# A change to a kernel

A Trainium2 kernel in Tile. Each change is traced through the code before it is run; then its result is given, and at the end why.

## The inputs

From the reference program:

~~~python
D_MODEL = 1024
BATCH = 1
SEQ = 256
DEPTH = 2
D_FF = 2816
N_EVEN = (DEPTH + 1) // 2
N_ODD = DEPTH // 2
N_ADA = 9
EPS = 1e-6
NEG_INF = -1e30
Q_BLOCK = 128
CONV_WIDTH = 512
CONV_GROUPS = 8
CONV_TAPS = 3
MLA_HEADS = 8
MLA_NOPE = 64
MLA_ROPE = 32
MLA_V = 64
Q_LORA = 256
KV_LORA = 128
ROPE_THETA = 10000.0
HY_IN = 3 * CONV_WIDTH + Q_LORA + KV_LORA + MLA_ROPE
HY_MIX = CONV_WIDTH + MLA_HEADS * MLA_V
NSA_HEADS = 16
NSA_KV_HEADS = 2
NSA_GROUP = NSA_HEADS // NSA_KV_HEADS
NSA_DK = 64
CMP_BLOCK = 32
CMP_STRIDE = 16
CMP_HID = 128
SLC_BLOCK = 64
N_SEL = 8
WINDOW = 512
FORCE_SCORE = 1e4
NSA_KV_W = 2 * NSA_KV_HEADS * NSA_DK
NSA_IN = NSA_HEADS * NSA_DK + 3 * NSA_KV_W + 3 * NSA_HEADS
N_MIXERS = 2
CONV_WIDTH_2 = 31
N_HEADS = 8
HEAD_DIM = 64
QK_WIDTH = N_HEADS * 2 * HEAD_DIM
V_WIDTH = N_HEADS * 2 * HEAD_DIM
RMS_EPS = 1e-6
SUBLN_EPS = 1e-5
LN_EPS = 1e-5
N_CONV_LAYERS = (DEPTH + 1) // 2
N_ATTN_LAYERS = DEPTH // 2
_drawn_inputs = setup_inputs
def setup_inputs(seed=0):
    out = dict(first_inputs(seed))
    for name, value in second_inputs(seed + 1).items():
        if name != "x":
            out[name + "_2"] = value
    return out
def setup_inputs(seed=0):
    import zlib
    import numpy as np
    out = dict(_drawn_inputs(seed))
    spreads = {}
    factors = {'norm_g': 3.615,
     'hy_q_norm': 8.0,
     'hy_kv_norm': 8.0,
     'nsa_cmp_pe': 21.264,
     'nsa_gate_b': 23.262,
     'attn_lambda_q1_2': 6.694,
     'attn_lambda_q2_2': 3.944,
     'conv_b_pw1_2': 2.667,
     'conv_ln_b_2': 2.809}
    for name, (base, spread) in spreads.items():
        noise = np.random.default_rng([zlib.crc32(name.encode()), seed]).standard_normal(out[name].shape)
        drawn = base * np.exp(spread * noise) if base else spread * noise
        out[name] = __import__('jax').numpy.asarray(drawn.astype(out[name].dtype))
    for name, factor in factors.items():
        out[name] = (out[name] * factor).astype(out[name].dtype)
    return out
~~~

## The kernel

This version passes the check below. Parts that the changes do not touch are left out, as marked.

~~~python
import math
from contextlib import ExitStack
import numpy as np
import concourse.bass as bass
import concourse.tile as tile
from concourse import mybir
from concourse.masks import make_identity
from concourse._compat import with_exitstack
F32 = mybir.dt.float32
F32R = mybir.dt.float32r
BF16 = mybir.dt.bfloat16
I32 = mybir.dt.int32
AF = mybir.ActivationFunctionType
ALU = mybir.AluOpType
AX = mybir.AxisListType
P = 128
D = 1024
KB = 8
DFF = 2816
NT = 2
SEQ = 256
NEG = -1.0e30
RSQRT_SEED = 0x5F3759DF
TWO_PI = 2.0 * math.pi
# ... lines 25 to 31 stand in the diff
        m, e = math.frexp(v)
        q = math.ldexp(round(math.ldexp(m, bits)), e - bits)
        parts.append(q)
# ... lines 35 to 38 left out
def kernel_body(ctx: ExitStack, tc: tile.TileContext, A, out, first=0, count=12):
# ... lines 40 to 48 left out
    def stile(shape, dt, tag, bufs):
        return (ada_pool if tag in ("aa", "ar") else sb).tile(shape, dt, tag=tag, name=nm(tag), bufs=bufs)
    def mtile(shape, dt, tag, bufs):
        return pools[-1].tile(shape, dt, tag=tag, name=nm(tag), bufs=bufs)
# ... lines 53 to 56 left out
        return stile([P, 4, P], F32R, "ht", 8)
    def gt(shape=(P, 4, P), dt=F32R):
# ... lines 59 to 62 left out
        return pp.tile([P, 512], F32, tag=tag, name=nm("ps" + tag), bufs=bufs)
    def abank():
        return psum("a", 4)
    def bank():
        return psum("s", 2)
    def tbank():
        return psum("t", 2)
    ident = const([P, P], F32, "ident")
    make_identity(nc, ident)
    identb = const([P, P], BF16, "identb")
    nc.vector.tensor_copy(identb, ident)
    ones = const([P, P], F32, "ones")
# ... lines 75 to 83 left out
    def bcast_row(dst, vec):
        n = vec.shape[-1]
# ... lines 86 to 93 stand in the diff
        nc.vector.tensor_scalar(y.bitcast(I32), v.bitcast(I32), -0.5, RSQRT_SEED, op0=ALU.mult, op1=ALU.add)
        nv = temp("rn")
        nc.vector.tensor_scalar(nv, v, -0.5, None, op0=ALU.mult)
        a = temp("ra")
        for _ in range(iters):
# ... lines 99 to 101 left out
            else:
                nc.vector.tensor_tensor(a, y, nv, op=ALU.mult)
                nc.vector.tensor_tensor(a, a, y, op=ALU.mult)
                nc.vector.scalar_tensor_tensor(y, a, 1.5, y, op0=ALU.add, op1=ALU.mult)
# ... lines 106 to 112 stand in the diff
        nc.vector.scalar_tensor_tensor(v, ss[:, 1:2], 1.0 / n, v, op0=ALU.mult, op1=ALU.add)
        return rsqrt_cols(v, 1)
    def transpose_bank(srcs, rows=P):
        ps = tbank()
        for i, s in enumerate(srcs):
            n = s.shape[-1]
            nc.tensor.transpose(ps[:n, i * P : i * P + rows], s, ident[:rows, :rows])
# ... lines 120 to 129 stand in the diff
            raw = stile([P, D], F32, "raw", NRAW)
            if extra:
                hi = mtile([P, D], F32R, "xh", NX)
                lo = mtile([P, D], F32R, "xl", NX)
            else:
                hi = stile([P, D], F32R, "wh", NW)
                lo = stile([P, D], F32R, "wl", NW)
            off = 0
            for ap, k in aps:
# ... lines 139 to 145 stand in the diff
    def blocks(w, r0, nb, c0, ncol, extra=False):
        per = max(1, D // ncol)
        res = []
        for b in range(0, nb, per):
            k = min(per, nb - b)
            src = w[r0 + b * P : r0 + (b + k) * P, c0 : c0 + ncol].rearrange("(k p) c -> p k c", p=P)
            res.append(Half([(src, k)], k, ncol, extra))
        return res
    def pair_blocks(wa, ca, wb, cb, nb, ncol):
        res = []
        for b in range(0, nb, 2):
            aps = [(w_[b * P : (b + 2) * P, c_ : c_ + ncol].rearrange("(k p) c -> p k c", p=P), 2)
                   for w_, c_ in ((wa, ca), (wb, cb))]
            res.append(Half(aps, 4, ncol))
        return res
    def mm3(ps, xh, xl, wh, wl, start, stop):
        nc.tensor.matmul(ps, xh, wh, start=start, stop=False, skip_group_check=True)
# ... lines 163 to 170 stand in the diff
        def settle(self, t):
            f = self.pending.pop(t, None)
            if f:
                f()
        def _tile(self, key):
            if key not in self.tiles:
                self.tiles[key] = (self.new(), self.new())
            return self.tiles[key]
        def write4(self, t, h, ps, eng=None):
            if not self.both:
                hi, lo = self._tile((t, h))
                f = "p a b -> p (a b)"
                split(ps, hi.rearrange(f), lo.rearrange(f), eng)
            else:
                for j in range(2):
                    hi, lo = self._tile((2 * h + j,))
                    hv = hi.rearrange("p a b -> p (a b)").rearrange("p (k s) -> p k s", k=2)
                    lv = lo.rearrange("p a b -> p (a b)").rearrange("p (k s) -> p k s", k=2)
                    split(
                        ps[:, j * 256 : (j + 1) * 256].rearrange("p (k s) -> p k s", k=2),
                        hv[:, :, t * P : (t + 1) * P],
                        lv[:, :, t * P : (t + 1) * P],
                        eng,
                    )
        def stat(self, t, kb):
            self.settle(t)
            if not self.both:
                hi, lo = self._tile((t, kb // 4))
                return hi[:, kb % 4, :], lo[:, kb % 4, :]
            hi, lo = self._tile((kb // 2,))
            o = 2 * (kb % 2) + t
            return hi[:, o, :], lo[:, o, :]
        def mov(self, kb):
            for t in range(NT):
                self.settle(t)
            hi, lo = self._tile((kb // 2,))
# ... lines 207 to 213 stand in the diff
            for t in ts:
# ... lines 215 to 220 stand in the diff
    def hsl(h):
        return slice(512 * h, 512 * (h + 1))
# ... lines 223 to 236 stand in the diff
                ps = transpose_bank([xn[h][:, i * P : (i + 1) * P] for i in range(4)])
                m = stile([P, 512], F32, "pm", 2)
                for i in range(4):
                    b = 4 * h + i
                    sl = slice(i * P, (i + 1) * P)
                    if h == 0:
                        nc.vector.tensor_scalar(
                            m[:, sl], ps[:, sl], s1[:, b : b + 1],
                            None if sh is None else sh[:, b : b + 1],
                            op0=ALU.mult, **({} if sh is None else {"op1": ALU.add}))
                    else:
                        nc.scalar.activation(
# ... lines 249 to 254 stand in the diff
    nc.sync.dma_start(crow, A["c"][0].rearrange("(k p) -> k p", p=P))
    psc = transpose_bank([crow], rows=KB)
    nc.scalar.activation(ccol, psc[:, :KB], AF.Silu)
    onesr = const([P, P], F32R, "onesr")
    nc.vector.tensor_copy(onesr, ones)
    def load_T(dst, rows_ap, new=None):
# ... lines 261 to 270 left out
    def pump(n):
        for _ in range(min(n, len(queue))):
            queue.pop(0)[1]()
    def drain(key):
# ... lines 275 to 277 left out
    def mod_load(l, idx, u):
        raw = stile([P, D], F32, "raw", NRAW)
        nc.sync.dma_start(raw, A["ada_w"][l][u * P : (u + 1) * P, idx * D : (idx + 1) * D])
        return raw
# ... lines 282 to 295 stand in the diff
        mods[l, idx] = col
    def sum_row(l, idx, a):
        r = row()
        for h in range(2):
            hi = stile([P, 512], F32R, "ar", 2)
            lo = stile([P, 512], F32R, "ar", 2)
            split(a[:, hsl(h)], hi, lo)
            ps = tbank()
            nc.tensor.matmul(ps, onesr, hi, start=True, stop=False)
            nc.tensor.matmul(ps, onesr, lo, start=False, stop=True)
            nc.scalar.activation(r[:, hsl(h)], ps, AF.Copy, scale=1.0 if idx == 5 else 0.5)
        mods[l, idx] = r
    def mod_row(l, idx):
        st = {}
        def part(u):
# ... lines 311 to 316 left out
            if u == 0 and idx % 3 != 2:
                nc.vector.tensor_scalar(a, raw, ccol[:, 0:1], None, op0=ALU.mult)
                return
            nc.vector.scalar_tensor_tensor(a, raw, ccol[:, u : u + 1], a, op0=ALU.mult, op1=ALU.add)
# ... lines 321 to 327 stand in the diff
        for i in idxs:
            a = mtile([P, D], F32, "fac", 2)
            sums.append(a)
            for u in range(KB):
# ... lines 332 to 342 left out
                    cols = load_cols()
# ... lines 344 to 353 stand in the diff
    def load_first():
# ... lines 355 to 367 left out
    def ffn(xT, wa, wb, w2, ca, cb, npump):
        accs = [[abank(), abank()] for _ in range(NT)]
# ... lines 370 to 372 left out
        def w2_mm(c, hs, t, k0=0):
            for i, h_ in enumerate(hs):
                xh, xl = gts[c].stat(t, k0 + i)
# ... lines 376 to 385 stand in the diff
            hi, lo = gts[c]._tile((t, 0))
            f = "p a b -> p (a b)"
            split(ps[:, :n], hi.rearrange(f)[:, :n], lo.rearrange(f)[:, :n])
        for c in range(nch):
# ... lines 390 to 392 left out
            if c == 0:
                ha = blocks(wa, 0, KB, ca + f0, n)
                hb = blocks(wb, 0, KB, cb + f0, n)
                for t in range(NT):
                    xT.settle(t)
                for t in range(NT):
# ... lines 399 to 405 stand in the diff
                    hs = blocks(w_, 0, KB, c_ + f0, n)
                    pump(npump)
                    ps = []
                    for t in range(NT):
                        ps.append(bank())
# ... lines 411 to 417 stand in the diff
                ps = [bank() for _ in range(NT)]
                for i, h_ in enumerate(hs):
                    for t in range(NT):
                        for j in range(2):
                            xh, xl = xT.stat(t, 2 * i + j)
                            for s in range(2):
# ... lines 424 to 430 stand in the diff
                continue
            hs = blocks(w2, chunks[c - 1][0], chunks[c - 1][1] // P, 0, D, True)
            pump(npump)
# ... lines 434 to 439 left out
            else:
# ... lines 441 to 443 left out
                for t in range(NT):
                    w2_mm(c - 1, hs, t)
                    w2_mm(c, last, t)
                    yield t, accs[t]
    def post_gate(t, ps, g, last=True):
        for h in range(2):
# ... lines 450 to 456 stand in the diff
            squares(f[h], ss[:, h : h + 1])
        rstd = rstd_of(ss, D, 1e-6)
        for h in range(2):
            tmp = stile([P, 512], F32, "tmp", 2)
# ... lines 461 to 467 stand in the diff
            xh = x[t][:, hsl(h)]
            nc.vector.scalar_tensor_tensor(xh, xh, rstd[:, 0:1], g[:, hsl(h)], op0=ALU.mult, op1=ALU.mult)
            sum_x(t, h)
    def bc(ap, n):
        return ap.unsqueeze(2).to_broadcast([ap.shape[0], ap.shape[1], n])
    def mid(ap, n):
        return ap.unsqueeze(1).to_broadcast([ap.shape[0], n, ap.shape[1]])
    def mov3(ps, h_, i, cb, mov, start, stop):
        wh, wl = (a[:, i, cb * P : (cb + 1) * P] for a in (h_.hi, h_.lo))
        mh, ml = mov
# ... lines 478 to 491 stand in the diff
                    for b_ in bias:
                        nc.tensor.matmul(accs[t][j], onesr[0:1, :], b_[:, hsl(j)], start=(b_ is bias[0]),
                                         stop=False, skip_group_check=True)
                mm_group({t: accs[t][j]}, yT, [t], [h_], 0, 512, k + (1 if bias else 0), KB + (1 if bias else 0),
                         off=-1 if bias else 0)
        n = min(NW, len(units))
        m = len(units) - n
        run(0, units[:n])
        run(1, units[: m + 1])
        run(0, units[n:])
        yield 0, accs[0]
        run(1, units[m + 1 :])
        yield 1, accs[1]
# ... lines 505 to 541 left out
        cb, sb_ = mid(cos, n), mid(sin, n)
# ... lines 543 to 549 left out
    def hybrid(xT, npump=6):
# ... lines 551 to 556 left out
        wc = const([P, 12], F32, "wc")
# ... lines 558 to 568 stand in the diff
            v = mtile([P, 2], F32, "hv", 2)
            nc.vector.tensor_scalar(v[:, 0:1], ss[:, 0:1], 1.0 / 256, 1e-6, op0=ALU.mult, op1=ALU.add)
            nc.vector.tensor_scalar(v[:, 1:2], ss[:, 1:2], 1.0 / 128, 1e-6, op0=ALU.mult, op1=ALU.add)
# ... lines 572 to 580 left out
            psT = transpose_bank([cn[:, i * P : (i + 1) * P] for i in range(3)])
            hi, lo = gt(), gt()
            split(psT[:, :384].rearrange("p (a b) -> p a b", b=P), hi[:, :3, :], lo[:, :3, :])
# ... lines 584 to 590 stand in the diff
            pump(npump)
            pss = []
            for t in range(NT):
# ... lines 594 to 605 stand in the diff
        qT = [mtile([P, 8, P], F32, "hq", 2) for _ in range(NT)]
        kT = [mtile([P, 4, 256], F32, "hk", 2) for _ in range(2)]
        for z in qT + kT:
# ... lines 609 to 657 left out
                g_ = mtile([P, 512], F32, "hu", 2)
# ... lines 659 to 663 left out
        def attend(t):
            nk = (t + 1) * P
            G = 512 // nk
# ... lines 667 to 699 left out
            yf = y.rearrange("p a b -> p (a b)")
            yT.write4(t, 1, transpose_bank([yf[:, i * P : (i + 1) * P] for i in range(4)]))
        attend(0)
# ... lines 703 to 709 stand in the diff
        bcast_row(gb_row, A["nsa_gate_b"][0])
# ... lines 711 to 718 left out
        cm01, cmneg = [], []
# ... lines 720 to 736 left out
        vn = [mtile([P, 2, 2, 64], F32, "nvn", 2) for _ in range(NT)]
        x2 = [mtile([P, 2, 256], F32, "ny", 2) for _ in range(2)]
        def kv_branch(t, br, ps):
# ... lines 740 to 743 left out
            nc.vector.tensor_copy(vn[t][:, br, :, :], ps[:, 128:256].rearrange("p (g d) -> p g d", d=64))
            psT = transpose_bank([kd[:, g, :, :].rearrange("p a b -> p (a b)") for g in range(2)])
            for e in range(2):
# ... lines 747 to 759 stand in the diff
            pc = ps[:, 0:256].rearrange("p (g d) -> p g d", d=64)
            for dup in range(2):
                nc.vector.tensor_copy(kd[:, :, dup, :], pc)
            psT = transpose_bank([kd[:, g, :, :].rearrange("p a b -> p (a b)") for g in range(4)])
            for kv in range(2):
                src = psT[:, kv * 256 : (kv + 1) * 256].rearrange("p (g s) -> p g s", s=P)
# ... lines 766 to 771 left out
        gates = []
        for t, ps in enumerate(z_chunk(1536, 304)):
            gts = mtile([P, 16, 3], F32, "ngt", 2)
            gf = gts.rearrange("p a b -> p (a b)")
            nc.vector.tensor_add(gf, ps[:, 256:304], gb_row)
# ... lines 777 to 783 stand in the diff
                w_ = gt((P, 4, P), F32)
                nc.sync.dma_start(
                    w_, A["nsa_cmp_w1"][0, kv, i * 512 : (i + 1) * 512, :].rearrange("(k p) c -> p k c", p=P))
                w1.append(w_)
            xk = mtile([P, 16, 2, 15], F32, "npT", 3)
            for g in range(2):
                v = x2[kv][:, g, :].rearrange("p (n a b) -> p a b n", a=8, b=2)
                for i in range(2):
                    nc.vector.tensor_tensor(
# ... lines 793 to 805 stand in the diff
            nc.scalar.dma_start(w2k[:, i, :], A["nsa_cmp_w2"][0, 0])
        w2v = const([P, 64], F32, "nw2v")
        nc.scalar.dma_start(w2v, A["nsa_cmp_w2"][0, 1])
        kc = const([P, 2, 2, 16], F32, "nkc")
        nc.gpsimd.memset(kc, 0.0)
        ph = bank()
# ... lines 812 to 816 left out
        bd = []
        for g in range(2):
# ... lines 819 to 821 left out
            nc.tensor.matmul(pv[:, :64], hr.rearrange("p a b -> p (a b)"), w2v, start=True, stop=True)
            vr = mtile([P, 64], F32, "nvr", 1)
            nc.vector.tensor_copy(vr, pv[:, :64])
# ... lines 825 to 861 stand in the diff
                    h = 2 * pr_ + e
                    ps = bank()
                    sv = ps[:, : 2 * nk].rearrange("p (b k) -> p b k", k=nk)
                    nc.tensor.matmul(sv, qT[t][:, 4 * g + pr_, :], kT[e][:, g, :, :nk],
# ... lines 866 to 878 stand in the diff
                    psT = transpose_bank([prs[e][:, b, j * P : (j + 1) * P] for e, b, j in grp])
# ... lines 880 to 908 stand in the diff
        loads = [load_T(b1, A["conv_b_pw1_2"][0].rearrange("(b p) -> b p", p=P), mtile)]
# ... lines 910 to 923 left out
        brh = const([1, D], F32R, "cbrh")
# ... lines 925 to 932 stand in the diff
                    for cb in range(2):
# ... lines 934 to 958 stand in the diff
        nc.scalar.activation(warm, ublk[7][:, 15:16], AF.Silu)
# ... lines 960 to 993 left out
        yT = XT()
        for t in range(NT):
# ... lines 996 to 1011 left out
            for h in range(2):
# ... lines 1013 to 1015 left out
                m = mtile([P, 512], F32, "cs", 2)
                for i in range(4):
                    b = 4 * h + i
                    sl = slice(i * P, (i + 1) * P)
# ... lines 1020 to 1026 stand in the diff
        lam = const([P, 2], F32, "lam2")
        for i in range(2):
# ... lines 1029 to 1038 left out
        gs = const([P, P], F32, "gsub")
# ... lines 1040 to 1053 left out
        def proj_T(c0, scale, by_map=False):
# ... lines 1055 to 1075 left out
        vn = {}
        hs = [blocks(w, 0, KB, 2 * D + 512 * c, 512) for c in range(2)]
# ... lines 1078 to 1084 left out
        yT = XT()
# ... lines 1086 to 1133 left out
        for g in range(2):
            kT = proj_T(D + 512 * g, 1.0, True)
# ... lines 1136 to 1142 stand in the diff
                drain((l, k))
            return mods[l, 3 * s + 1], mods[l, 3 * s]
# ... lines 1145 to 1147 left out
        def post(t, ps):
            drain((l, 3 * s + 2))
# ... lines 1150 to 1156 stand in the diff
        def begin():
# ... lines 1158 to 1164 stand in the diff
    def ffn1(l, j, npump):
# ... lines 1166 to 1170 left out
    stages = [
        ada_stage(0, 0, ffn1(0, 0, 2)), ada_stage(0, 1, hybrid), ada_stage(0, 2, ffn1(0, 1, 3)),
        ada_stage(1, 0, ffn1(1, 0, 2)), ada_stage(1, 1, nsa), ada_stage(1, 2, ffn1(1, 1, 3)),
        plain_stage(0, 0, ffn2(0, 0)), plain_stage(0, 1, conformer, both=True),
        plain_stage(0, 2, ffn2(0, 1)),
# ... lines 1176 to 1182 stand in the diff
                sum_x(t, h)
            prep(t, xT, stages[0]["get"], mtile if first < 6 else None)
    if first < 6:
        l0, s0 = first // 3, first % 3
        with tc.tile_pool(name="first", bufs=1) as mx:
# ... lines 1188 to 1201 left out
    for i, st in enumerate(stages):
        if first + i == 6:
            ada.close()
# ... lines 1205 to 1211 stand in the diff
                if nxt and t == 1:
                    nxT.settle(0)
# ... lines 1214 to 1219 left out
        xT = nxT if nxt else None
# ... lines 1221 to 1247 left out
~~~

## The check

Each version is built for the chip and then run in the instruction-level simulator with its race detector on. The run must end, and the outputs must be finite and agree with the reference within bounds. A version can fail by a data race, a semaphore race, a deadlock, NaN or inf, wrong values, a read of memory that it has not written, or a refusal by the build. The simulator fills memory that was never written with NaN and refuses most reads of bytes that still belong to an earlier tile. Tile gives a tile its slot at its first write; tiles of one tag take their slots in the order in which the code first writes them, while other ready work may be reordered; a deadlock over slots is found when the kernel is built. The race detector takes semaphore waits and drains, with what follows from them, as order. Queue order serves between TensorE's matmuls and transposes, except in the row-tile case below; on another engine it does not order a compute instruction's write after an earlier compute instruction's read, whatever the distance. It also counts as data races, when nothing orders them, two engines on one PSUM bank and 32-partition quadrant, reads included; two matmuls from different row tiles of one tiling mode into one bank and quadrant; and two Pool instructions in which different Q7 cores both read or both write the same 16 partitions, the cores being counted from each operand's start partition. A wait on an engine's compute instruction covers its earlier compute instructions. Most reads of SBUF or PSUM bytes last written under another tensor's name are refused, padding included.

## Change 1, to the kernel above

~~~diff
--- before.py
+++ after.py
@@ -25,7 +25,10 @@
 NW = 7
 NX = 6
 NRAW = 5
-PE_TAPS = (0, 0, 0, 16, 31, 31, 31, 31)
+EARLY = 1
+GA = 99
+GD = 99
+PE_TAPS = (0, 0, 0, 0, 25, 31, 31, 31)
 def _split_const(v, bits):
     parts = []
     for _ in range(2):
@@ -86,8 +89,8 @@
         nc.scalar.dma_start(dst, bass.AP(tensor=vec.tensor, offset=vec.offset, ap=[[0, P], [1, n]]))
     def rsqrt_cols(v, n, iters=3):
         def temp(tag, dt=F32):
-            if n <= 16:
-                return stile([P, 16], dt, tag, 3)[:, :n]
+            if n <= 8:
+                return stile([P, 8], dt, tag, 6 if tag == "ry" else 3)[:, :n]
             return mtile([P, n], dt, tag + "w", 1)
         eng = nc.vector
         y = temp("ry")
@@ -106,7 +109,7 @@
         return y
     def squares(src, ss):
         junk = stile([P, 512], BF16, "jk", 2)
-        nc.scalar.activation(junk[:, : src.shape[-1]], src, AF.Square, accum_out=ss)
+        return nc.scalar.activation(junk[:, : src.shape[-1]], src, AF.Square, accum_out=ss)
     def rstd_of(ss, n, eps):
         v = stile([P, 1], F32, "rv", 3)
         nc.vector.tensor_scalar(v, ss[:, 0:1], 1.0 / n, eps, op0=ALU.mult, op1=ALU.add)
@@ -120,10 +123,18 @@
         return ps
     def split(src, hi, lo, eng=None):
         if eng is None:
-            nc.scalar.activation(hi, src, AF.Copy)
+            a = nc.scalar.activation(hi, src, AF.Copy)
         else:
-            eng.tensor_copy(hi, src)
-        nc.vector.tensor_sub(lo, src, hi)
+            a = eng.tensor_copy(hi, src)
+        return a, nc.vector.tensor_sub(lo, src, hi)
+    gates = {}
+    def behind(ins, key):
+        g = gates.get(key)
+        if g is not None:
+            tc.add_manual_dep(
+                ins.ins, g.ins.name,
+                mybir.DependencyInfo(mybir.DependencyClass.NoSync, mybir.DependencyReason.DATA),
+                reason="the chain between two stages goes first")
     class Half:
         def __init__(self, aps, nb, ncol, extra=False):
             n = nb * ncol
@@ -139,7 +150,12 @@
                 dst = raw[:, off : off + k * ncol].rearrange("p (a b) -> p a b", b=ncol)
                 nc.sync.dma_start(dst, ap)
                 off += k * ncol
-            split(raw[:, :n], hi[:, :n], lo[:, :n])
+            a, v = split(raw[:, :n], hi[:, :n], lo[:, :n])
+            i = gates["n"] = gates.get("n", 0) + 1
+            if i > GA:
+                behind(a, "act")
+            if i > GD:
+                behind(v, "dve")
             self.nb = nb
             self.hi = hi[:, :n].rearrange("p (a b) -> p a b", b=ncol)
             self.lo = lo[:, :n].rearrange("p (a b) -> p a b", b=ncol)
@@ -163,8 +179,10 @@
         nc.tensor.matmul(ps, xh, wl, start=False, stop=False, skip_group_check=True)
         nc.tensor.matmul(ps, xl, wh, start=False, stop=stop, skip_group_check=True)
     class XT:
-        def __init__(self, both=False, new=None):
+        def __init__(self, both=False, new=None, late=False):
             self.both = both
+            self.late = late
+            self.rstd = {}
             self.new = new or gt
             self.tiles = {}
             self.pending = {}
@@ -207,7 +225,7 @@
             o = 2 * (kb % 2)
             f = "p a b -> p (a b)"
             return hi[:, o : o + 2, :].rearrange(f), lo[:, o : o + 2, :].rearrange(f)
-    def mm_group(dst, xT, ts, hs, c0, c1, k0=0, nk=None, off=0):
+    def mm_group(dst, xT, ts, hs, c0, c1, k0=0, nk=None, off=0, between=None):
         k = k0
         nk = sum(h.nb for h in hs) if nk is None else nk
         for h in hs:
@@ -215,6 +233,8 @@
                 for i in range(h.nb):
                     xh, xl = xT.stat(t, k + i + off)
                     mm3(dst[t], xh, xl, h.hi[:, i, c0:c1], h.lo[:, i, c0:c1], k + i == 0, k + i == nk - 1)
+                    for _ in range(min(2, len(between or ()))):
+                        between.pop(0)()
             k += h.nb
     x = [const([P, D], F32, f"x{t}") for t in range(NT)]
     xss = {}
@@ -223,14 +243,19 @@
     def sum_x(t, h):
         if h == 0:
             xss[t] = stile([P, 2], F32, "ss", 6)
-        squares(x[t][:, hsl(h)], xss[t][:, h : h + 1])
+        return squares(x[t][:, hsl(h)], xss[t][:, h : h + 1])
     def prep(t, xT, get, new=None):
-        rstd = rstd_of(xss[t], D, 1e-6)
+        rstd = None if xT.late else rstd_of(xss[t], D, 1e-6)
         xn = []
         for h in range(2):
+            if xT.late:
+                xn.append(x[t][:, hsl(h)])
+                continue
             n_ = (new or stile)([P, 512], F32, "xn", 4 if new else 2)
-            nc.vector.tensor_scalar(n_, x[t][:, hsl(h)], rstd[:, 0:1], None, op0=ALU.mult)
+            v = nc.vector.tensor_scalar(n_, x[t][:, hsl(h)], rstd[:, 0:1], None, op0=ALU.mult)
             xn.append(n_)
+        if t == 0 and not xT.late:
+            gates["dve"] = v
         def finish():
             s1, sh = get()
             for h in range(2):
@@ -249,6 +274,8 @@
                             m[:, sl], ps[:, sl], AF.Copy if sh is None else AF.Identity,
                             scale=s1[:, b : b + 1], **({} if sh is None else {"bias": sh[:, b : b + 1]}))
                 xT.write4(t, h, m, nc.vector if h else None)
+            if xT.late:
+                xT.rstd[t] = rstd_of(xss[t], D, 1e-6)
         xT.pending[t] = finish
     ccol = const([P, KB], F32, "ccol")
     crow = stile([P, P], F32, "lt", 2)[:KB]
@@ -282,14 +309,13 @@
     def mod_bias(l, idx, a):
         nc.gpsimd.memset(a, 0.0)
         nc.scalar.dma_start(a[0:1, :], A["ada_b"][l : l + 1, idx * D : (idx + 1) * D])
-    def sum_mm(ps, a):
-        for b in range(KB):
-            nc.tensor.matmul(ps[:, b : b + 1], a[:, b * P : (b + 1) * P], ones[:, 0:1], start=True, stop=True,
-                             skip_group_check=True)
-        return ps
-    def sum_cols(l, idx, ps):
+    def sum_cols(l, idx, a):
         col = stile([P, KB], F32, "mcol", 6)
-        nc.vector.tensor_tensor(col, ps[:, :KB], bcol[l][:, idx * KB : (idx + 1) * KB], op=ALU.add)
+        for h in range(2):
+            ps = transpose_bank([a[:, (4 * h + i) * P : (4 * h + i + 1) * P] for i in range(4)])
+            nc.vector.tensor_reduce(col[:, 4 * h : 4 * h + 4], ps.rearrange("p (b i) -> p b i", i=P),
+                                    axis=AX.X, op=ALU.add)
+        nc.vector.tensor_tensor(col, col, bcol[l][:, idx * KB : (idx + 1) * KB], op=ALU.add)
         if idx % 3 == 1:
             g0 = (l * 3 + idx // 3) * KB
             nc.vector.scalar_tensor_tensor(col, col, 1.0, gcol[:, g0 : g0 + KB], op0=ALU.add, op1=ALU.mult)
@@ -321,7 +347,7 @@
         for u in range(KB):
             queue.append(((l, idx), lambda u=u: part(u)))
         queue.append(((l, idx), lambda: (
-            sum_row(l, idx, st["a"]) if idx % 3 == 2 else sum_cols(l, idx, sum_mm(tbank(), st["a"])))))
+            sum_row(l, idx, st["a"]) if idx % 3 == 2 else sum_cols(l, idx, st["a"]))))
     def first_rows(l, idxs, then):
         n = 0
         sums = []
@@ -344,10 +370,8 @@
                 if n == 14:
                     for f in cols:
                         f()
-        ps = abank()
-        pss = [sum_mm(ps[:, n * KB : (n + 1) * KB], a) for n, a in enumerate(sums)]
-        for i, ps in zip(idxs, pss):
-            sum_cols(l, i, ps)
+        for i, a in zip(idxs, sums):
+            sum_cols(l, i, a)
     gcol = const([P, 48], F32, "gcol")
     gcol2 = const([P, 48], F32, "gcol2")
     bcol = [const([P, 72], F32, f"bcol{l}") for l in range(2)]
@@ -376,10 +400,15 @@
                 for h in range(2):
                     mm3(accs[t][h], xh, xl, h_.hi[:, 0, hsl(h)], h_.lo[:, 0, hsl(h)],
                         c == 0 and k0 + i == 0, c == nch - 1 and k0 + i == chunks[c][1] // P - 1)
-        def gate(psa, psb, n):
+        def gate(t, psa, psb, n):
             g = mtile([P, 512], F32, "g", 4)[:, :n]
-            nc.scalar.activation(g, psa, AF.Silu)
-            nc.vector.tensor_tensor(g, g, psb, op=ALU.mult)
+            if xT.late:
+                r = xT.rstd[t][:, 0:1]
+                nc.scalar.activation(g, psa, AF.Silu, scale=r)
+                nc.vector.scalar_tensor_tensor(g, psb, r, g, op0=ALU.mult, op1=ALU.mult)
+            else:
+                nc.scalar.activation(g, psa, AF.Silu)
+                nc.vector.tensor_tensor(g, g, psb, op=ALU.mult)
             return g
         def put_T(c, t, g, n):
             ps = transpose_bank([g[:, i * P : (i + 1) * P] for i in range(n // P)])
@@ -399,7 +428,7 @@
                     pa, pb = bank(), bank()
                     mm_group({t: pa}, xT, [t], ha, 0, n)
                     mm_group({t: pb}, xT, [t], hb, 0, n)
-                    gs.append(gate(pa, pb, n))
+                    gs.append(gate(t, pa, pb, n))
             elif n == 512:
                 pss = []
                 for w_, c_ in ((wa, ca), (wb, cb)):
@@ -411,7 +440,7 @@
                         mm_group(ps, xT, [t], hs, 0, n)
                     pss.append(ps)
                 for t in range(NT):
-                    gs.append(gate(pss[0][t], pss[1][t], n))
+                    gs.append(gate(t, pss[0][t], pss[1][t], n))
             else:
                 hs = pair_blocks(wa, ca + f0, wb, cb + f0, KB, n)
                 pump(npump)
@@ -424,7 +453,7 @@
                                 mm3(ps[t][:, s * n : (s + 1) * n], xh, xl, h_.hi[:, 2 * s + j, :],
                                     h_.lo[:, 2 * s + j, :], i + j + s == 0, 2 * i + j == KB - 1)
                 for t in range(NT):
-                    gs.append(gate(ps[t][:, :n], ps[t][:, n : 2 * n], n))
+                    gs.append(gate(t, ps[t][:, :n], ps[t][:, n : 2 * n], n))
             if c == 0:
                 for t in range(NT):
                     put_T(c, t, gs[t], n)
@@ -450,7 +479,9 @@
             tmp = stile([P, 512], F32, "tmp", 2)
             nc.vector.tensor_tensor(tmp, ps[h], g[:, hsl(h)], op=ALU.mult)
             nc.vector.tensor_add(x[t][:, hsl(h)], x[t][:, hsl(h)], tmp)
-            sum_x(t, h)
+            a = sum_x(t, h)
+        if t == 0:
+            gates.update(act=a, n=0)
     def post_rms(t, f, g, scale):
         ss = stile([P, 2], F32, "ss", 6)
         for h in range(2):
@@ -461,7 +492,9 @@
             xh = x[t][:, hsl(h)]
             nc.vector.scalar_tensor_tensor(tmp, f[h], rstd[:, 0:1], g[:, hsl(h)], op0=ALU.mult, op1=ALU.mult)
             nc.vector.scalar_tensor_tensor(xh, tmp, scale, xh, op0=ALU.mult, op1=ALU.add)
-            sum_x(t, h)
+            a = sum_x(t, h)
+        if t == 0:
+            gates.update(act=a, n=0)
     def final_norm(t, g):
         rstd = rstd_of(xss[t], D, 1e-6)
         for h in range(2):
@@ -478,14 +511,16 @@
         nc.tensor.matmul(ps, wh, mh, start=start, stop=False, skip_group_check=True)
         nc.tensor.matmul(ps, wh, ml, start=False, stop=False, skip_group_check=True)
         nc.tensor.matmul(ps, wl, mh, start=False, stop=stop, skip_group_check=True)
-    def out_proj(yT, w, npump, bias=None):
-        accs = [[abank(), abank()] for _ in range(NT)]
+    def out_units(w, npump):
         units = []
         for i in range(2):
-            hs = [blocks(w, 512 * i, 4, 512 * j, 512) for j in range(2)]
+            for u in range(2):
+                k = 4 * i + 2 * u
+                units += [(k, j, blocks(w, k * P, 2, 512 * j, 512)[0]) for j in range(2)]
             pump(npump)
-            for u in range(2):
-                units += [(4 * i + 2 * u, j, hs[j][u]) for j in range(2)]
+        return units
+    def out_proj(yT, units, bias=None):
+        accs = [[abank(), abank()] for _ in range(NT)]
         def run(t, us):
             for k, j, h_ in us:
                 if k == 0 and bias:
@@ -558,11 +593,19 @@
         load_T(wc, A["hy_conv_w"][0].rearrange("j (b p) -> (j b) p", p=P))
         scale = 96.0 ** -0.5
         us = blocks(w, 0, KB, 1536, 416)
+        zu = blocks(w, 0, KB, 0, 512)
+        pump(npump)
         lat = []
         krs = []
+        us_sb = []
         for t in range(NT):
             ps = abank()
             mm_group({t: ps[:, :416]}, xT, [t], us, 0, 416)
+            psu = abank()
+            mm_group({t: psu}, xT, [t], zu, 0, 512)
+            u_ = mtile([P, 512], F32, "hu", 2)
+            nc.scalar.activation(u_, psu, AF.Copy)
+            us_sb.append(u_)
             ss = mtile([P, 2], F32, "hss", 2)
             squares(ps[:, :256], ss[:, 0:1])
             squares(ps[:, 256:384], ss[:, 1:2])
@@ -584,7 +627,6 @@
             lat.append((hi, lo))
         yT = XT()
         vT = mtile([P, 4, 256], F32, "hvT", 1)
-        us_sb = []
         cs = []
         def z_chunk(c0):
             hs = blocks(w, 0, KB, c0, 512)
@@ -594,12 +636,6 @@
                 pss.append(abank())
                 mm_group(pss, xT, [t], hs, 0, 512)
             return pss
-        def conv_u():
-            for t, ps in enumerate(z_chunk(0)):
-                u_ = mtile([P, 512], F32, "hu", 2)
-                nc.scalar.activation(u_, ps, AF.Copy)
-                us_sb.append(u_)
-        conv_u()
         uq = blocks(A["hy_w_uq"][0], 0, 2, 0, 768)
         ukv = blocks(A["hy_w_ukv"][0], 0, 1, 0, 1024)[0]
         vn = [mtile([P, 8, 64], F32, "hvn", 2) for _ in range(NT)]
@@ -703,7 +739,7 @@
         conv_c()
         attend(1)
         conv_b()
-        yield from out_proj(yT, A["hy_w_out"][0], 1)
+        yield from out_proj(yT, out_units(A["hy_w_out"][0], 1))
     def nsa(xT, npump=6):
         w = A["nsa_w_in"][0]
         gb_row = const([P, 48], F32, "gb_row")
@@ -747,13 +783,13 @@
                 es = slice(e * 64, (e + 1) * 64)
                 nc.scalar.activation(kT[e][es, :, br, t * P : (t + 1) * P],
                                      psT[es, : 2 * P].rearrange("p (g k) -> p g k", k=P), AF.Copy)
-        def z_chunk(c0, n):
+        def z_chunk(c0, n, between=None):
             hs = blocks(w, 0, KB, c0, n)
             pump(npump)
             pss = []
             for t in range(NT):
                 pss.append(abank())
-                mm_group([ps[:, :n] for ps in pss], xT, [t], hs, 0, n)
+                mm_group([ps[:, :n] for ps in pss], xT, [t], hs, 0, n, between=between)
             return pss
         for t, ps in enumerate(z_chunk(1024, 512)):
             kd = mtile([P, 4, 2, 64], F32, "np", 3)
@@ -777,7 +813,8 @@
             nc.scalar.activation(gf, gf, AF.Sigmoid)
             gates.append(gts)
             kv_branch(t, 1, ps[:, 0:256])
-        hids = []
+        between = []
+        phs = []
         for kv in range(2):
             w1 = []
             for i in range(4):
@@ -793,13 +830,26 @@
                         xk[:, 8 * i : 8 * i + 8, g, :], v[:, :, 0, i : i + 15],
                         bc(peT[:, kv * 16 + 8 * i : kv * 16 + 8 * i + 8], 15), op=ALU.add)
             ph = bank()
+            phs.append(ph)
             for j in range(16):
-                nc.tensor.matmul(ph[:, :30], w1[j // 4][:, j % 4, :],
-                                 xk[:, j, :, :].rearrange("p a b -> p (a b)"),
-                                 start=(j == 0), stop=(j == 15))
+                between.append(lambda ph=ph, w1=w1, xk=xk, j=j: nc.tensor.matmul(
+                    ph[:, :30], w1[j // 4][:, j % 4, :], xk[:, j, :, :].rearrange("p a b -> p (a b)"),
+                    start=(j == 0), stop=(j == 15)))
+        qT = [mtile([P, 8, P], F32, "nqT", 2) for _ in range(NT)]
+        def q_chunk(g, between=None):
+            for t, ps in enumerate(z_chunk(512 * g, 512, between)):
+                qn = mtile([P, 512], F32, "nqn", 2)
+                nc.scalar.activation(qn, ps, AF.Copy, scale=0.125)
+                psT = transpose_bank([qn[:, i * P : (i + 1) * P] for i in range(4)])
+                nc.vector.tensor_copy(qT[t][:, 4 * g : 4 * g + 4, :].rearrange("p a b -> p (a b)"), psT)
+        q_chunk(0, between)
+        for f in between:
+            f()
+        hids = []
+        for kv in range(2):
             hid = mtile([P, 2, 16], F32, "nhid", 2)
             nc.gpsimd.memset(hid, 0.0)
-            nc.scalar.activation(hid[:, :, 0:15], ph[:, :30].rearrange("p (g n) -> p g n", n=15), AF.Silu)
+            nc.scalar.activation(hid[:, :, 0:15], phs[kv][:, :30].rearrange("p (g n) -> p g n", n=15), AF.Silu)
             hids.append(hid)
         w2k = const([P, 2, 64], F32, "nw2k")
         for i in range(2):
@@ -825,37 +875,14 @@
             b_ = mtile([P, 8, 64], F32, "nbd", 2)
             nc.vector.tensor_tensor(b_, mid(vr, 8), bc(bmask, 64), op=ALU.mult)
             bd.append(b_)
-        qT = [mtile([P, 8, P], F32, "nqT", 2) for _ in range(NT)]
-        def q_chunk(g):
-            for t, ps in enumerate(z_chunk(512 * g, 512)):
-                qn = mtile([P, 512], F32, "nqn", 2)
-                nc.scalar.activation(qn, ps, AF.Copy, scale=0.125)
-                psT = transpose_bank([qn[:, i * P : (i + 1) * P] for i in range(4)])
-                nc.vector.tensor_copy(qT[t][:, 4 * g : 4 * g + 4, :].rearrange("p a b -> p (a b)"), psT)
         yT = XT()
         def attend(t, g):
             nk = (t + 1) * P
             nb = t + 1
-            ps = bank()
-            for i in range(8):
-                nc.tensor.matmul(ps[:, i * 16 : (i + 1) * 16], qT[t][:, 4 * g + i // 2, :],
-                                 kc[:, i % 2, g, :], start=(i == 0), stop=False, skip_group_check=True)
-            nc.tensor.matmul(ps[:, :P], identb, cmneg[t], start=False, stop=True, skip_group_check=True)
-            pv = ps[:, :P].rearrange("p (h n) -> p h n", n=16)
-            mx = mtile([P, 8], F32, "nmx", 2)
-            nc.vector.tensor_reduce(mx, pv, axis=AX.X, op=ALU.max)
-            pc = mtile([P, 8, 16], F32, "npc", 1)
-            nc.vector.tensor_tensor(pc, pv, bc(mx, 16), op=ALU.subtract)
-            nc.scalar.activation(pc, pc, AF.Exp)
-            nc.vector.tensor_tensor(pc, pc, cm01[t], op=ALU.mult)
-            sc = mtile([P, 8], F32, "nsc", 2)
-            nc.vector.tensor_reduce(sc, pc, axis=AX.X, op=ALU.add)
-            nc.vector.tensor_scalar(sc, sc, 1e-20, None, op0=ALU.max)
-            nc.vector.reciprocal(sc, sc)
-            nc.vector.tensor_tensor(sc, sc, gates[t][:, 8 * g : 8 * g + 8, 0], op=ALU.mult)
-            nc.vector.tensor_tensor(pc, pc, bc(sc, 16), op=ALU.mult)
+            o = abank()
+            ov = o.rearrange("p (h d) -> p h d", d=64)
+            cps = abank()
             ssum = mtile([P, 8, 2], F32, "nsm", 2)
-            ov = [abank().rearrange("p (h d) -> p h d", d=64) for _ in range(2)]
             for pr_ in range(4):
                 prs = []
                 for e in range(2):
@@ -866,13 +893,42 @@
                                      start=True, stop=False, skip_group_check=True)
                     nc.tensor.matmul(sv[:, :, nk - P : nk], identb, mask2, start=False, stop=True,
                                      skip_group_check=True)
+                    nc.tensor.matmul(cps[:, h * 16 : (h + 1) * 16], qT[t][:, 4 * g + pr_, :],
+                                     kc[:, e, g, :], start=(h == 0), stop=False, skip_group_check=True)
                     nm_ = mtile([P, 2], F32, "nnm", 4)
                     nc.vector.tensor_reduce(nm_, sv, axis=AX.X, op=ALU.max, negate=True)
-                    p_ = mtile([P, 2, nk], F32, "np", 3)
+                    p_ = mtile([P, 2, nk], F32, "np", 4)
                     for b in range(2):
                         nc.scalar.activation(p_[:, b, :], sv[:, b, :], AF.Exp, bias=nm_[:, b : b + 1],
                                              accum_out=ssum[:, h, b : b + 1])
                     prs.append(p_)
+                rs = ssum[:, 2 * pr_ : 2 * pr_ + 2, :]
+                nc.vector.tensor_scalar(rs, rs, 1e-20, None, op0=ALU.max)
+                nc.vector.reciprocal(rs, rs)
+                h0 = 8 * g + 2 * pr_
+                nc.vector.tensor_tensor(rs, rs, gates[t][:, h0 : h0 + 2, 1:3], op=ALU.mult)
+                for e in range(2):
+                    for b in range(2):
+                        r = rs[:, e, b : b + 1]
+                        if b:
+                            nc.scalar.activation(prs[e][:, b, :], prs[e][:, b, :], AF.Copy, scale=r)
+                        else:
+                            nc.vector.tensor_scalar(prs[e][:, b, :], prs[e][:, b, :], r, None, op0=ALU.mult)
+                if pr_ == 3:
+                    nc.tensor.matmul(cps[:, :P], identb, cmneg[t], start=False, stop=True, skip_group_check=True)
+                    pv = cps[:, :P].rearrange("p (h n) -> p h n", n=16)
+                    mx = mtile([P, 8], F32, "nmx", 2)
+                    nc.vector.tensor_reduce(mx, pv, axis=AX.X, op=ALU.max)
+                    pc = mtile([P, 8, 16], F32, "npc", 1)
+                    nc.vector.tensor_tensor(pc, pv, bc(mx, 16), op=ALU.subtract)
+                    nc.scalar.activation(pc, pc, AF.Exp)
+                    nc.vector.tensor_tensor(pc, pc, cm01[t], op=ALU.mult)
+                    sc = mtile([P, 8], F32, "nsc", 2)
+                    nc.vector.tensor_reduce(sc, pc, axis=AX.X, op=ALU.add)
+                    nc.vector.tensor_scalar(sc, sc, 1e-20, None, op0=ALU.max)
+                    nc.vector.reciprocal(sc, sc)
+                    nc.vector.tensor_tensor(sc, sc, gates[t][:, 8 * g : 8 * g + 8, 0], op=ALU.mult)
+                    nc.vector.tensor_tensor(pc, pc, bc(sc, 16), op=ALU.mult)
                 blocks = [(e, b, j) for e in range(2) for b in range(2) for j in range(nb)]
                 for i0 in range(0, len(blocks), 4):
                     grp = blocks[i0 : i0 + 4]
@@ -880,29 +936,22 @@
                     pT = mtile([P, 4, P], F32, "npT", 3)
                     nc.vector.tensor_copy(pT.rearrange("p a b -> p (a b)"), psT)
                     for i, (e, b, j) in enumerate(grp):
-                        nc.tensor.matmul(ov[b][:, 2 * pr_ + e, :], pT[:, i, :], vn[j][:, b, g, :],
-                                         start=(j == 0), stop=(j == nb - 1), skip_group_check=True)
+                        nc.tensor.matmul(ov[:, 2 * pr_ + e, :], pT[:, i, :], vn[j][:, b, g, :],
+                                         start=(b == 0 and j == 0), stop=False, skip_group_check=True)
             psT = transpose_bank([pc.rearrange("p a b -> p (a b)")])
             pcT = mtile([P, P], F32, "npcT", 1)
             nc.vector.tensor_copy(pcT, psT[:, :P])
-            pco = bank()
-            nc.tensor.matmul(pco, pcT, bd[g].rearrange("p a b -> p (a b)"), start=True, stop=True)
-            nc.vector.tensor_scalar(ssum, ssum, 1e-20, None, op0=ALU.max)
-            nc.vector.reciprocal(ssum, ssum)
-            nc.vector.tensor_tensor(ssum, ssum, gates[t][:, 8 * g : 8 * g + 8, 1:3], op=ALU.mult)
-            y = mtile([P, 8, 64], F32, "ny", 2)
-            y2 = mtile([P, 8, 64], F32, "ny", 2)
-            nc.vector.tensor_tensor(y, ov[0], bc(ssum[:, :, 0], 64), op=ALU.mult)
-            nc.vector.tensor_tensor(y2, ov[1], bc(ssum[:, :, 1], 64), op=ALU.mult)
-            nc.vector.tensor_add(y, y, y2)
-            yf = y.rearrange("p a b -> p (a b)")
-            nc.vector.tensor_tensor(yf, yf, pco, op=ALU.add)
-            yT.write4(t, g, transpose_bank([yf[:, i * P : (i + 1) * P] for i in range(4)]))
-        for g in range(2):
-            q_chunk(g)
-            for t in range(NT):
-                attend(t, g)
-        yield from out_proj(yT, A["nsa_w_out"][0], 1)
+            nc.tensor.matmul(o, pcT, bd[g].rearrange("p a b -> p (a b)"), start=False, stop=True,
+                             skip_group_check=True)
+            y = mtile([P, 512], F32, "nqn", 2)
+            nc.scalar.activation(y, o, AF.Copy)
+            yT.write4(t, g, transpose_bank([y[:, i * P : (i + 1) * P] for i in range(4)]))
+        attend(0, 0)
+        q_chunk(1)
+        attend(1, 0)
+        attend(0, 1)
+        attend(1, 1)
+        yield from out_proj(yT, out_units(A["nsa_w_out"][0], 1))
     def conformer(xT):
         w = A["conv_w_pw1_2"][0]
         b1 = const([P, 16], F32, "cb1")
@@ -925,8 +974,43 @@
         brl = const([1, D], F32R, "cbrl")
         loads.append(lambda: split(brow, brh, brl))
         ublk, usp = [], {}
-        for i in range(4):
-            hs = pair_blocks(w, 256 * i, w, D + 256 * i, KB, 256)
+        for b in range(8):
+            u_ = mtile([P, 286], F32, "cut", 8)
+            nc.gpsimd.memset(u_[:, 0:15], 0.0)
+            nc.gpsimd.memset(u_[:, 271:286], 0.0)
+            ublk.append(u_)
+        def glu(b, t0, n, a, g):
+            sg = mtile([P, 256], F32, "csg", 2)[:, :n]
+            nc.scalar.activation(sg, g, AF.Sigmoid, bias=b1[:, 8 + b : 9 + b])
+            nc.vector.scalar_tensor_tensor(ublk[b][:, 15 + t0 : 15 + t0 + n], a, b1[:, b : b + 1], sg,
+                                           op0=ALU.add, op1=ALU.mult)
+        def early(i, hs, t):
+            ps = abank()
+            for u, h_ in enumerate(hs):
+                for j in range(2):
+                    xh, xl = xT.stat(t, 2 * u + j)
+                    for s in range(2):
+                        mm3(ps[:, s * 256 : (s + 1) * 256], xh, xl, h_.hi[:, 2 * s + j, :], h_.lo[:, 2 * s + j, :],
+                            u + j + s == 0, 2 * u + j == KB - 1)
+            z = mtile([P, 512], F32, "cs", 2)
+            nc.scalar.activation(z, ps, AF.Copy)
+            return z
+        def early_T(i, t, z):
+            ps = transpose_bank([z[:, k * P : (k + 1) * P] for k in range(4)])
+            for cb in range(2):
+                glu(2 * i + cb, t * P, P, ps[:, cb * P : (cb + 1) * P], ps[:, (2 + cb) * P : (3 + cb) * P])
+        def pair(i):
+            return pair_blocks(w, 256 * i, w, D + 256 * i, KB, 256)
+        hss = [pair(i) for i in range(EARLY)]
+        for t in range(NT):
+            zs = [early(i, hss[i], t) for i in range(EARLY)]
+            if t == 0:
+                for f in loads:
+                    f()
+            for i in range(EARLY):
+                early_T(i, t, zs[i])
+        for i in range(EARLY, 4):
+            hs = pair(i)
             pa, pg = abank(), abank()
             for u, h_ in enumerate(hs):
                 for s, ps in enumerate((pa, pg)):
@@ -934,25 +1018,16 @@
                         for j in range(2):
                             mov3(ps[:, cb * 256 : (cb + 1) * 256], h_, 2 * s + j, cb, xT.mov(2 * u + j),
                                  u + j + cb == 0, 2 * u + j == KB - 1)
-            if i == 0:
-                for f in loads:
-                    f()
             for cb in range(2):
                 b = 2 * i + cb
                 sl = slice(cb * 256, (cb + 1) * 256)
-                sg = mtile([P, 256], F32, "csg", 2)
-                nc.scalar.activation(sg, pg[:, sl], AF.Sigmoid, bias=b1[:, 8 + b : 9 + b])
-                u_ = mtile([P, 286], F32, "cut", 6)
-                nc.gpsimd.memset(u_[:, 0:15], 0.0)
-                nc.gpsimd.memset(u_[:, 271:286], 0.0)
-                nc.vector.scalar_tensor_tensor(u_[:, 15:271], pa[:, sl], b1[:, b : b + 1], sg,
-                                               op0=ALU.add, op1=ALU.mult)
-                ublk.append(u_)
+                glu(b, 0, 256, pa[:, sl], pg[:, sl])
                 if PE_TAPS[b]:
                     uh = mtile([P, 286], F32R, "cuh", 5)
                     ul = mtile([P, 286], F32R, "cul", 5)
-                    split(u_, uh, ul)
+                    split(ublk[b], uh, ul)
                     usp[b] = (uh, ul)
+        units = out_units(A["conv_w_pw2_2"][0], 0)
         cT = [mtile([P, 4, 256], F32, "ccT", 2) for _ in range(2)]
         bd = cols["conv_b_dw_2"]
         warm = mtile([P, 1], F32, "cw", 1)
@@ -1020,7 +1095,7 @@
                     nc.scalar.activation(m[:, sl], ps[:, sl], AF.Silu, scale=cols["conv_ln_g_2"][:, b : b + 1],
                                          bias=cols["conv_ln_b_2"][:, b : b + 1])
                 yT.write4(t, h, m, nc.vector)
-        yield from out_proj(yT, A["conv_w_pw2_2"][0], 0, (brh, brl))
+        yield from out_proj(yT, units, (brh, brl))
     def diff(xT):
         w = A["attn_w_qkv_2"][0]
         linit = 0.8 - 0.6 * math.exp(-0.3 * 1)
@@ -1136,7 +1211,7 @@
             qT = proj_T(512 * g, 0.125)
             for t in range(NT):
                 attend(t, g, qT, kT)
-        yield from out_proj(yT, A["attn_w_o_2"][0], 0)
+        yield from out_proj(yT, out_units(A["attn_w_o_2"][0], 0))
     def ada_stage(l, s, body):
         def get():
             for k in (3 * s, 3 * s + 1):
@@ -1150,7 +1225,7 @@
             post_gate(t, ps, mods[l, 3 * s + 2])
             if "fg" in st:
                 final_norm(t, st["fg"])
-        st = {"both": False, "get": get, "begin": begin, "body": body, "post": post}
+        st = {"both": False, "late": False, "get": get, "begin": begin, "body": body, "post": post}
         return st
     def plain_stage(l, s, body, both=False):
         g0 = 32 + l * KB if s == 1 else (2 * l + s // 2) * KB
@@ -1158,7 +1233,7 @@
             v = A["mix_norm_post_2"][l] if s == 1 else A["ffn_norm_post_2"][l, s // 2]
             st["g"] = load_row(v)
         st = {
-            "both": both, "get": lambda: (gcol2[:, g0 : g0 + KB], None), "begin": begin, "body": body,
+            "both": both, "late": s != 1, "get": lambda: (gcol2[:, g0 : g0 + KB], None), "begin": begin, "body": body,
             "post": lambda t, f: post_rms(t, f, st["g"], 1.0 if s == 1 else 0.5),
         }
         return st
@@ -1176,7 +1251,7 @@
         plain_stage(1, 0, ffn2(1, 0)), plain_stage(1, 1, diff, both=True),
         plain_stage(1, 2, ffn2(1, 1)),
     ][first : first + count]
-    xT = XT(stages[0]["both"], ht)
+    xT = XT(stages[0]["both"], ht, stages[0]["late"])
     def prep_first():
         for t in range(NT):
             for h in range(2):
@@ -1205,7 +1280,7 @@
         nxt = stages[i + 1] if i + 1 < len(stages) else None
         st["begin"]()
         if nxt:
-            nxT = XT(nxt["both"], ht)
+            nxT = XT(nxt["both"], ht, nxt["late"])
         with tc.tile_pool(name=f"stage{i}", bufs=1) as mx:
             pools.append(mx)
             for t, o in st["body"](xT):
~~~

### Trace

1. Hunks in order.
 - Constants: `EARLY`, `GA`, `GD`, `PE_TAPS`.
 - `rsqrt_cols`: stile limit 16 to 8 columns, `"ry"` 6 slots.
 - `squares`, `split`, `sum_x` return instructions; new dict `gates` and `behind`; `Half` counts splits.
 - `XT.late`, `rstd`; `mm_group(between=)`; `prep` may skip normalisation.
 - `sum_cols`: transpose plus `tensor_reduce`, tag "t", instead of matmuls with `ones`; `first_rows` drops its `abank`.
 - `gate(t, ...)` scales by rstd.
 - `post_gate`, `post_rms` fill `gates`.
 - `out_proj` splits off `out_units` (tags "raw", "wh", "wl").
 - `hybrid`: `zu` created beside `us`, `conv_u` gone.
 - `nsa`: compression matmuls interleaved into `q_chunk(0)`; `attend` puts both value branches and the compressed branch in one bank `o`, scores in `cps`; "np" 4, `y` on "nqn".
 - `conformer`: `early`, `glu`, "cut" 8, early `units`.
 - Stage dicts carry `late`.

2. `behind`. Does an odd dependency arise? `i > GA` needs more than 99 Halves between resets. An ffn makes 5 chunks x 8 + 4 + 22 = 66 (2816 = 5 x 512 + 256), and `gates.update(act=a, n=0)` resets at each stage's t = 0. Hybrid, nsa, diff and conformer make fewer. The branch is never taken. In `nsa`, the local `gates = []` shadows the dict only there; `Half` and `post_gate` close over the outer one. Closed.

3. `late`. `finish` transposes raw `x[t]`, scales by `s1` (`sh` is None for a plain stage), then sets `xT.rstd[t]`. `x[t]` changes next in that stage's post, after `xT.settle(t)` at c = 0. `gate` computes silu(r·a) and (b·r)·g, equal to normalised inputs. `"ry"` allocations from rstd(0) to the last gate are two or three of 6. `xss[t]` on "ss", 6 slots, sees at most four tiles in that span. Closed.

4. `sum_cols`. The h-th bank holds `ps[c, i*P + p] = a[p, (4h+i)*P + c]`; the reduce over p gives `col[c, 4h+i]`, a sum over partitions as before. One PSUM input on VectorE, fp32, is legal. `transpose_bank` writes all 512 columns. `a` is fully written by `part(0)`. Closed.

5. `hybrid` slots. `us`: 1024 // 416 = 2, so 4 Halves; `zu`: 4. Eight on 7 "wh" slots. `zu[3]` needs `us[0]` released, which needs the t = 1 matmuls that the code writes after the t = 0 matmuls on `zu[3]`. Cycle? The t = 1 matmuls into `ps` need a third "a" slot of 4, after `psu` of t = 0 has its first write, which `zu[0]` supplies. They need `finish(1)`; its "t" bank follows the t = 0 `cn` transposes, which descend from `ps`, not `psu`. None depends on `zu[3]`, and ready work may pass it. One "raw" slot of 5 stays held; the pumped loads have four. No cycle in the printed lines; some risk remains because it relies on reordering.

6. `out_units`. Creation order is now units order. The eighth waits for `units[0]`, released by `run(1, units[: m + 1])` with m = 1, before `run(0, units[n:])`. In `conformer` it is created early; printed lines show no other "wh" tile before `out_proj`. Closed as far as printed.

7. `between`. 32 closures; `mm_group` pops 2 after each of 8 k blocks for each of two t: 16 + 16 = 32. Both `ph` banks take the two "s" slots; `q_chunk(0)` uses "a" and "t" only. `phs[kv]` are read into `hids` before the next `bank()`. `xk` uses two of 3 "npT". Defaults bind `ph`, `w1`, `xk`, `j`. The slot count inside `gt` is left out, yet kv = 0 matmuls can free its tiles without kv = 1. Closed.

8. `cps` bits. `start=(h == 0)` clears the bank once; heads 1 to 7 find bits clear in their 16 columns and overwrite, setting them; then `identb`/`cmneg` with `start=False` over columns 0..127 adds. Correct.

9. `o` bits. Lines: `nc.tensor.matmul(ov[:, 2 * pr_ + e, :], ..., start=(b == 0 and j == 0), stop=False, ...)` and at the end `nc.tensor.matmul(o, pcT, bd[g]..., start=False, stop=True, ...)`. Does the last one add for every head?
 - Trip pr_ = 0, e = 0, t = 0 (nb = 1): b = 0 has start True: the bank's bits clear, columns 0..63 are written and set. b = 1 adds. Good.
 - e = 1: b = 0, j = 0 has start True again. The Trainium skill's PSUM page says a `first_mm` matmul clears the bits, not the data, over the whole 2 KiB bank on every quadrant written. The output has 128 partitions, so all four quadrants. Columns 0..63 keep data but lose their bits; 64..127 are set.
 - Middle trip pr_ = 2, e = 0: head 4 clears the bits of head 3.
 - Last trip pr_ = 3, e = 1: head 7 clears everything else, then sets 448..511.
 - Final matmul over 512 columns with start False: bits set only on 448..511, so it adds there; on 0..447 the bits are clear, so it overwrites with the compressed branch alone.
 Within one head nothing else clears between b = 0 and b = 1, so the per-head sums were right until the last write. The old code kept `pco` in its own bank and added it on VectorE, so repeated starts were harmless there.

10. Does a later line restore them? `nc.scalar.activation(y, o, AF.Copy)` copies `o` straight to `y`, then `write4`. The selected and window contributions of heads 0..6 are gone for both g and both t. All numbers stay finite: old data are replaced by `pcT` x `bd`. `skip_group_check=True` silences the group check on these matmuls.

11. Rest of `attend`. `rs` folds 1/sum and the gate into `prs` before transposition: equal to the old scaling. `mx`, `pc`, `sc` use `cps` after the `cmneg` matmul. `p_` asks "np" for 4 while `kd` asks 3; how the pool treats unequal counts is not in the printed lines, so nothing is concluded. PSUM: 4 "a", 2 "s", 2 "t" = 8 banks as before.

12. `conformer` early path. `early` starts only at u + j + s == 0, one start per bank. `z` columns 0..255 are values and 256..511 gates; `early_T` pairs `cb` with `2 + cb`. `loads` run before the first `glu` reads `b1`. The edges of `u_` are memset, the middle is written in two halves of 128. `PE_TAPS` is nonzero only for b = 4..7, four of 5 "cuh". Closed.

13. Weighing. Step 9 holds on every schedule that respects the written order: seven of eight heads per bank lose two of three branches in the nsa stage, which feeds x and the output. Slot questions in steps 5 and 11 are only possible faults, though they would be met at build. The forecast is finite but wrong values.

Verdict before the run: it gives wrong values (chance of passing: 4 in 100).

### Result

The version was refused by the build.

~~~text
AssertionError: In a pool, same tags must have the same bufs, align_bytes and offset, but bufs 4 != 3 or align_bytes 32 != 32 or offset None != None for np
  line 1286, in kernel_body: for t, o in st["body"](xT):
  line 949, in nsa: attend(0, 0)
  line 900, in attend: p_ = mtile([P, 2, nk], F32, "np", 4)
  line 55, in mtile: return pools[-1].tile(shape, dt, tag=tag, name=nm(tag), bufs=bufs)
~~~

## Trying a fix

The refusal is the question that step 11 left open: one tag of a pool must have one count, and the request of 4 for "np" in `attend` meets the 3 already set by `kd`. Step 9 names a second fault, behind it: repeated starts clear earlier heads' bits in bank `o`. The repair gives `p_` 3 slots and leaves one start per bank.

~~~diff
--- before.py
+++ after.py
@@ -898,5 +898,5 @@
                     nm_ = mtile([P, 2], F32, "nnm", 4)
                     nc.vector.tensor_reduce(nm_, sv, axis=AX.X, op=ALU.max, negate=True)
-                    p_ = mtile([P, 2, nk], F32, "np", 4)
+                    p_ = mtile([P, 2, nk], F32, "np", 3)
                     for b in range(2):
                         nc.scalar.activation(p_[:, b, :], sv[:, b, :], AF.Exp, bias=nm_[:, b : b + 1],
@@ -938,5 +938,6 @@
                     for i, (e, b, j) in enumerate(grp):
                         nc.tensor.matmul(ov[:, 2 * pr_ + e, :], pT[:, i, :], vn[j][:, b, g, :],
-                                         start=(b == 0 and j == 0), stop=False, skip_group_check=True)
+                                         start=(pr_ == 0 and e == 0 and b == 0 and j == 0), stop=False,
+                                         skip_group_check=True)
             psT = transpose_bank([pc.rearrange("p a b -> p (a b)")])
             pcT = mtile([P, P], F32, "npcT", 1)
~~~

All printed "np" requests now say 3, and no space is added. A pair holds two `p_` tiles, and the next pair's second waits for a release that needs no later tile. In `o` the first matmul clears the bank, each later head overwrites its own clear columns, and the last matmul adds on all 512. Slot deadlocks, such as the eight "wh" tiles of `hybrid`, and the SBUF total are only judged later in the build, so some risk stays. Chance of passing: 77 in 100.

The patched version passed the check.

The run confirms that both hunks together build and give values within bounds; it was not run on a chip. The patch cures both faults: the "np" counts agree, and one start in `o` leaves every head's sum to be added to. It gives up the fourth "np" slot that the change asked for. The other way would be to raise every other "np" request of that pool, the printed `kd` among them, to 4; some may stand in left-out lines. No run tested either hunk alone.

## Why change 1 failed

Tiles of one tag in one pool share their slots, so the pool takes one `bufs` for the tag and the build enforces it. `kd` and `p_` both go through `mtile` to `pools[-1]`, the stage pool; before the change both asked for the same count.

The second rule is from the Trainium skill's page "PSUM — Partial Sum Buffer": a start clears bits over the whole bank on the quadrants written. Before the change `pco` had its own bank, so no later matmul added across heads.

On a chip. The build refuses this version, so no program exists and nothing reaches a chip.

The trace in hindsight. Step 11 went wrong. It set the two counts for "np" side by side and then wrote that "nothing is concluded"; step 13 called it only a possible fault while admitting that it would be met at build. Two different requests for one tag in one pool conflict. A refusal while building precedes any value, so it had to rank first, and the verdict of wrong values named the wrong failure.

Steps 9 and 10 describe a second fault in the code, which the patched version removes; the old start line was not run alone, so no run showed its wrong values. Step 5's slot worry is not borne out: the patched version keeps those lines and builds.

To carry over. When a change alters the `bufs` of a tag, find every other tile call with that tag in the same pool and compare the counts; a mismatch is refused at build, ahead of any fault in values.
